# Hyena filter window loading and its wait on VectorE, with the placement of the Sqrt table load on ScalarE, in the two-layer trunk

A Trainium2 kernel in raw Bass, reviewed for correctness before it was run.

## The reference

~~~python
import math
import jax, jax.numpy as jnp
from jax import lax
import numpy as np
D_MODEL = 1024
BATCH = 1
SEQ = 256
DEPTH = 2
DEC_BATCH = 1
DEC_SEQ = 512
PAST_LEN = 128
N_MEM = 256
HY_WIDTH = 512
HY_CONV = 3
HY_EMB = 33
HY_BANDS = (HY_EMB - 1) // 2
HY_ORDER = 64
HY_DECAY_TARGET = 1e-2
HY_FAST_PCT = 0.3
HY_SLOW_PCT = 1.5
SSM_WIDTH = 512
SSM_HEAD_DIM = 64
SSM_HEADS = SSM_WIDTH // SSM_HEAD_DIM
SSM_GROUPS = 2
SSM_STATE = 128
SSM_CONV = 5
SSM_CHUNK = 128
BC_WIDTH = SSM_GROUPS * SSM_STATE
XBC_WIDTH = SSM_WIDTH + 2 * BC_WIDTH
MIX_WIDTH = HY_WIDTH + SSM_WIDTH
IN_WIDTH = 3 * HY_WIDTH + SSM_WIDTH + XBC_WIDTH + 2 * SSM_HEADS
XA_HEADS = 4
XA_HEAD_DIM = D_MODEL // XA_HEADS
D_FF = 4 * D_MODEL
EPS = 1e-5
kernel_name = "hyena_ssd_parallel_encoder"
f32 = jnp.float32
def rmsnorm(x, w):
    xf = x.astype(f32)
    y = xf * lax.rsqrt(jnp.mean(xf * xf, axis=-1, keepdims=True) + EPS) * w.astype(f32)
    return y.astype(x.dtype)
def centred_dwconv(x, w, b):
    K = w.shape[0]
    pad = K // 2
    L = x.shape[1]
    xp = jnp.pad(x, ((0, 0), (pad, pad), (0, 0)))
    return sum(xp[:, k:k + L] * w[k] for k in range(K)) + b
def hyena_filters(L, fw1, fb1, fw2, fb2, fw3, fb3, freq):
    t = jnp.linspace(0.0, 1.0, L, dtype=f32)[:, None]
    w = (2.0 * math.pi / L) * jnp.arange(L, dtype=f32)[:, None]
    f = jnp.linspace(1e-4, HY_BANDS - 1, HY_BANDS, dtype=f32)[None, :]
    feats = jnp.concatenate([t, jnp.cos(f * w), -jnp.sin(f * w)], axis=-1)
    fr = freq.astype(f32)
    h = jnp.sin(fr * (feats @ fw1.astype(f32) + fb1.astype(f32)))
    h = jnp.sin(fr * (h @ fw2.astype(f32) + fb2.astype(f32)))
    h = (h @ fw3.astype(f32) + fb3.astype(f32)).reshape(L, 2, HY_WIDTH)
    max_decay = math.log(HY_DECAY_TARGET) / HY_FAST_PCT
    min_decay = math.log(HY_DECAY_TARGET) / HY_SLOW_PCT
    deltas = jnp.abs(jnp.linspace(min_decay, max_decay, HY_WIDTH, dtype=f32))
    h = h * jnp.exp(-t * deltas)[:, None, :]
    return h[:, 0], h[:, 1]
def bidir_long_conv(u, h_fwd, h_bwd):
    L = u.shape[1]
    k = jnp.concatenate([h_fwd, jnp.zeros((1, h_fwd.shape[1]), f32), h_bwd[:0:-1]], axis=0)
    kf = jnp.fft.rfft(k, n=2 * L, axis=0)
    uf = jnp.fft.rfft(u.astype(f32), n=2 * L, axis=1)
    return jnp.fft.irfft(uf * kf[None], n=2 * L, axis=1)[:, :L]
def segsum_exp(a):
    q = a.shape[-1]
    cs = jnp.cumsum(a, axis=-1)
    diff = cs[..., :, None] - cs[..., None, :]
    mask = jnp.tril(jnp.ones((q, q), dtype=bool))
    return jnp.where(mask, jnp.exp(jnp.where(mask, diff, 0.0)), 0.0)
def ssd_scan(x, dt, A, B, C):
    b, l, h, p = x.shape
    g, n = B.shape[2], B.shape[3]
    r = h // g
    q = SSM_CHUNK
    c = l // q
    xd = (x.astype(f32) * dt[..., None]).reshape(b, c, q, g, r, p)
    dA = (dt * A.astype(f32)).reshape(b, c, q, g, r).transpose(0, 3, 4, 1, 2)
    Bc = B.astype(f32).reshape(b, c, q, g, n)
    Cc = C.astype(f32).reshape(b, c, q, g, n)
    a_cs = jnp.cumsum(dA, axis=-1)
    Lmat = segsum_exp(dA)
    cb = jnp.einsum("bclgn,bcsgn->bgcls", Cc, Bc)
    y_diag = jnp.einsum("bgrcls,bcsgrp->bclgrp", cb[:, :, None] * Lmat, xd)
    decay_states = jnp.exp(a_cs[..., -1:] - a_cs)
    states = jnp.einsum("bcsgn,bgrcs,bcsgrp->bcgrpn", Bc, decay_states, xd)
    chunk_decay = jnp.exp(a_cs[..., -1])
    def step(hstate, inp):
        s, d = inp
        return hstate * d[..., None, None] + s, hstate
    h0 = jnp.zeros((b, g, r, p, n), f32)
    _, prev = lax.scan(step, h0, (jnp.moveaxis(states, 1, 0), jnp.moveaxis(chunk_decay, -1, 0)))
    prev = jnp.moveaxis(prev, 0, 1)
    y_off = jnp.einsum("bclgn,bcgrpn,bgrcl->bclgrp", Cc, prev, jnp.exp(a_cs))
    return (y_diag + y_off).reshape(b, l, h, p)
def hybrid_mixer(u, p, i):
    b, L, _ = u.shape
    proj = u @ p["w_in"][i]
    o1 = 3 * HY_WIDTH
    o2 = o1 + SSM_WIDTH
    o3 = o2 + XBC_WIDTH
    hy = centred_dwconv(proj[..., :o1], p["hy_conv_w"][i], p["hy_conv_b"][i])
    x0, x1, v = jnp.split(hy, 3, axis=-1)
    h_fwd, h_bwd = hyena_filters(L, p["hy_fw1"][i], p["hy_fb1"][i], p["hy_fw2"][i], p["hy_fb2"][i],
                                 p["hy_fw3"][i], p["hy_fb3"][i], p["hy_sin_freq"][i])
    z = (v * x1).astype(f32)
    z = bidir_long_conv(z, h_fwd, h_bwd) + z * p["hy_bias"][i].astype(f32)
    y_hy = rmsnorm(x0.astype(f32) * z, p["hy_norm"][i])
    gate = proj[..., o1:o2]
    xbc = jax.nn.silu(centred_dwconv(proj[..., o2:o3], p["ssm_conv_w"][i], p["ssm_conv_b"][i]))
    xs = xbc[..., :SSM_WIDTH].reshape(b, L, SSM_HEADS, SSM_HEAD_DIM)
    Bm = xbc[..., SSM_WIDTH:SSM_WIDTH + BC_WIDTH].reshape(b, L, SSM_GROUPS, SSM_STATE)
    Cm = xbc[..., SSM_WIDTH + BC_WIDTH:].reshape(b, L, SSM_GROUPS, SSM_STATE)
    dt = jax.nn.softplus(proj[..., o3:].astype(f32).reshape(b, L, 2, SSM_HEADS)
                         + p["ssm_dt_bias"][i].astype(f32))
    A = -jnp.exp(p["ssm_A_log"][i].astype(f32))
    y_f = ssd_scan(xs, dt[:, :, 0], A[0], Bm, Cm)
    y_b = ssd_scan(xs[:, ::-1], dt[:, ::-1, 1], A[1], Bm[:, ::-1], Cm[:, ::-1])[:, ::-1]
    y_ssm = y_f + y_b + xs.astype(f32) * p["ssm_D"][i].astype(f32)[:, None]
    y_ssm = rmsnorm(y_ssm.reshape(b, L, SSM_WIDTH) * jax.nn.silu(gate.astype(f32)), p["ssm_norm"][i])
    y = jnp.concatenate([y_hy, y_ssm], axis=-1).astype(u.dtype)
    return y @ p["w_out"][i]
def memory_cross_attention(u, mem_n, w_q, w_kv, w_o):
    b, L, _ = u.shape
    m = mem_n.shape[1]
    q = (u @ w_q).reshape(b, L, XA_HEADS, XA_HEAD_DIM)
    kv = (mem_n @ w_kv).reshape(b, m, 2, XA_HEADS, XA_HEAD_DIM)
    k, v = kv[:, :, 0], kv[:, :, 1]
    s = jnp.einsum("bqhd,bkhd->bhqk", q.astype(f32), k.astype(f32)) * (XA_HEAD_DIM ** -0.5)
    a = jax.nn.softmax(s, axis=-1)
    o = jnp.einsum("bhqk,bkhd->bqhd", a, v.astype(f32)).reshape(b, L, D_MODEL).astype(u.dtype)
    return o @ w_o
def trunk(x, mem, p):
    for i in range(DEPTH):
        x = x + hybrid_mixer(rmsnorm(x, p["norm_mix"][i]), p, i).astype(x.dtype)
        x = x + memory_cross_attention(rmsnorm(x, p["norm_xattn"][i]), rmsnorm(mem, p["norm_mem"][i]),
                                       p["w_q"][i], p["w_kv"][i], p["w_o"][i]).astype(x.dtype)
        hdn = rmsnorm(x, p["norm_mlp"][i]) @ p["w_up"][i]
        x = x + (jnp.square(jax.nn.relu(hdn)) @ p["w_down"][i]).astype(x.dtype)
    return rmsnorm(x, p["norm_final"])
def setup_inputs(seed: int = 0) -> dict:
    key = jax.random.key(seed)
    ks = iter(jax.random.split(key, 40))
    def nrm(shape, scale):
        return scale * jax.random.normal(next(ks), shape, f32)
    def gain(shape):
        return 1.0 + nrm(shape, 0.02)
    dt0 = jnp.exp(jax.random.uniform(next(ks), (DEPTH, 2, SSM_HEADS), f32, math.log(1e-3), math.log(1e-1)))
    dt_bias = dt0 + jnp.log(-jnp.expm1(-dt0))
    a_log = jnp.log(jax.random.uniform(next(ks), (DEPTH, 2, SSM_HEADS), f32, 1.0, 16.0))
    return {
        "x_prompt": nrm((BATCH, SEQ, D_MODEL), 1.0),
        "x_sample": nrm((DEC_BATCH, DEC_SEQ, D_MODEL), 1.0),
        "mem_prompt": nrm((BATCH, N_MEM, D_MODEL), 1.0),
        "mem_sample": nrm((DEC_BATCH, N_MEM, D_MODEL), 1.0),
        "norm_mix": gain((DEPTH, D_MODEL)),
        "w_in": nrm((DEPTH, D_MODEL, IN_WIDTH), D_MODEL ** -0.5),
        "hy_conv_w": nrm((DEPTH, HY_CONV, 3 * HY_WIDTH), HY_CONV ** -0.5),
        "hy_conv_b": nrm((DEPTH, 3 * HY_WIDTH), 0.02),
        "hy_fw1": nrm((DEPTH, HY_EMB, HY_ORDER), HY_EMB ** -0.5),
        "hy_fb1": nrm((DEPTH, HY_ORDER), 0.02),
        "hy_fw2": nrm((DEPTH, HY_ORDER, HY_ORDER), HY_ORDER ** -0.5),
        "hy_fb2": nrm((DEPTH, HY_ORDER), 0.02),
        "hy_fw3": nrm((DEPTH, HY_ORDER, 2 * HY_WIDTH), HY_ORDER ** -0.5),
        "hy_fb3": nrm((DEPTH, 2 * HY_WIDTH), 0.02),
        "hy_sin_freq": gain((DEPTH, HY_ORDER)),
        "hy_bias": nrm((DEPTH, HY_WIDTH), 0.1),
        "hy_norm": gain((DEPTH, HY_WIDTH)),
        "ssm_conv_w": nrm((DEPTH, SSM_CONV, XBC_WIDTH), SSM_CONV ** -0.5),
        "ssm_conv_b": nrm((DEPTH, XBC_WIDTH), 0.02),
        "ssm_dt_bias": dt_bias,
        "ssm_A_log": a_log,
        "ssm_D": gain((DEPTH, SSM_HEADS)),
        "ssm_norm": gain((DEPTH, SSM_WIDTH)),
        "w_out": nrm((DEPTH, MIX_WIDTH, D_MODEL), MIX_WIDTH ** -0.5),
        "norm_xattn": gain((DEPTH, D_MODEL)),
        "norm_mem": gain((DEPTH, D_MODEL)),
        "w_q": nrm((DEPTH, D_MODEL, D_MODEL), D_MODEL ** -0.5),
        "w_kv": nrm((DEPTH, D_MODEL, 2 * D_MODEL), D_MODEL ** -0.5),
        "w_o": nrm((DEPTH, D_MODEL, D_MODEL), D_MODEL ** -0.5),
        "norm_mlp": gain((DEPTH, D_MODEL)),
        "w_up": nrm((DEPTH, D_MODEL, D_FF), D_MODEL ** -0.5),
        "w_down": nrm((DEPTH, D_FF, D_MODEL), D_FF ** -0.5),
        "norm_final": gain((D_MODEL,)),
    }
def reference(x_prompt, x_sample, mem_prompt, mem_sample, norm_mix, w_in, hy_conv_w, hy_conv_b,
              hy_fw1, hy_fb1, hy_fw2, hy_fb2, hy_fw3, hy_fb3, hy_sin_freq, hy_bias, hy_norm,
              ssm_conv_w, ssm_conv_b, ssm_dt_bias, ssm_A_log, ssm_D, ssm_norm, w_out,
              norm_xattn, norm_mem, w_q, w_kv, w_o, norm_mlp, w_up, w_down, norm_final):
    p = dict(norm_mix=norm_mix, w_in=w_in, hy_conv_w=hy_conv_w, hy_conv_b=hy_conv_b,
             hy_fw1=hy_fw1, hy_fb1=hy_fb1, hy_fw2=hy_fw2, hy_fb2=hy_fb2, hy_fw3=hy_fw3, hy_fb3=hy_fb3,
             hy_sin_freq=hy_sin_freq, hy_bias=hy_bias, hy_norm=hy_norm,
             ssm_conv_w=ssm_conv_w, ssm_conv_b=ssm_conv_b, ssm_dt_bias=ssm_dt_bias, ssm_A_log=ssm_A_log,
             ssm_D=ssm_D, ssm_norm=ssm_norm, w_out=w_out,
             norm_xattn=norm_xattn, norm_mem=norm_mem, w_q=w_q, w_kv=w_kv, w_o=w_o,
             norm_mlp=norm_mlp, w_up=w_up, w_down=w_down, norm_final=norm_final)
    y_prompt = trunk(x_prompt, mem_prompt, p)
    y_sample = trunk(x_sample, mem_sample, p)
    return (y_prompt, y_sample)
_drawn_inputs = setup_inputs
def setup_inputs(seed=0):
    import zlib
    import numpy as np
    out = dict(_drawn_inputs(seed))
    spreads = {}
    factors = {'hy_sin_freq': 3.323,
     'hy_norm': 3.898,
     'ssm_D': 8.0,
     'ssm_norm': 3.972,
     'norm_xattn': 8.0,
     'norm_mem': 8.0,
     'norm_mlp': 2.688,
     'norm_final': 2.743}
    for name, (base, spread) in spreads.items():
        noise = np.random.default_rng([zlib.crc32(name.encode()), seed]).standard_normal(out[name].shape)
        drawn = base * np.exp(spread * noise) if base else spread * noise
        out[name] = __import__('jax').numpy.asarray(drawn.astype(out[name].dtype))
    for name, factor in factors.items():
        out[name] = (out[name] * factor).astype(out[name].dtype)
    return out
~~~

## The kernel before

This version failed with a semaphore race:

~~~text
SemaphoreRace: DVE (I-13700) waits for semaphore $149 windows_in >= 16, which can be met by SP (I-226) (incremented it to 16) and also by SP (I-228) (incremented it to 48): on hardware the wait may pass after either.
~~~

Parts that the change does not touch are left out, as marked.

~~~python
from contextlib import ExitStack
import numpy as np
import concourse.bass as bass
from concourse import mybir
F32 = mybir.dt.float32
F32R = mybir.dt.float32r
ALU = mybir.AluOpType
ACT = mybir.ActivationFunctionType
AX = mybir.AxisListType
P = 128
DEPTH = 2
D = 1024
KT = D // P
LP, LS = 256, 512
T = LP + LS
TT = T // P
NMEM = 256
M2 = 2 * NMEM
HY = 512
SSM = 512
HEADS = 8
GROUPS = 2
XH = 4
XD = D // XH
QUARTERS = 4
EPS = 1e-5
NEG = -1e30
SEQS = ((0, 2), (2, 6))
SEGS = ((0, LP), (LP, T))
C_IN, C_GATE, C_OUT, C_V0, C_K, C_V1, C_Q, C_O, C_MLP = 0, 20, 24, 32, 36, 44, 48, 56, 64
CH = C_MLP + 16 * QUARTERS
AHEAD = 2
T_IN, T_OUT, T_K, T_Q, T_O, T_MLP = 0, 20, 28, 36, 44, 52
TILES = T_MLP + 64
N_FEAT, N_WIN, N_FWD, N_INV = 0, 1, 4, 10
DFT = N_INV + 3
_off = 0
PAR = {}
# ... lines 39 to 44 left out
NPAR = _off
CONST = {n: i * P for i, n in enumerate(("ident", "upper", "lower", "maskf", "maskb", "ones"))}
# ... lines 47 to 50 left out
NCONST = CONST["head"] + 4
TWO_PI = 2 * np.pi
PI_PARTS = []
# ... lines 54 to 59 left out
ROUND = 1.5 * 2 ** 23
V_LAYER = 286
# ... lines 62 to 68 left out
def build_trunk(nc, xT, memT, wstream, dft, fw3, params, consts, yT):
    ctx = ExitStack()
    with ctx:
        def sem(name):
            return ctx.enter_context(nc.semaphore(name))
        BASE = 16512
        TB = 4 * KT * T
# ... lines 76 to 89 left out
        X = place("X", [P, KT, T], oX)
# ... lines 91 to 165 left out
        G = [ctx.enter_context(nc.psum_tensor(f"G{i}", [P, 1024], F32)) for i in range(2)]
        M = [ctx.enter_context(nc.psum_tensor(f"M{i}", [P, 1024], F32)) for i in range(2)]
        MB = [M[0][:, 0:512], M[0][:, 512:1024], M[1][:, 0:512], M[1][:, 512:1024]]
        GB = [G[0][:, 0:512], G[0][:, 512:1024], G[1][:, 0:512], G[1][:, 512:1024]]
# ... lines 170 to 196 left out
        conv_x, silu_d = sem("conv_for_silu"), sem("silu_done")
        gate_mm, gate_ev, win_in = sem("gate_product"), sem("gate_evacuated"), sem("windows_in")
        f_mm, f_arg, f_sin = sem("filter_product"), sem("filter_arg"), sem("filter_sin")
        f_h, z_rdy, fw3_r = sem("filter_ready"), sem("z_ready"), sem("fw3_split")
# ... lines 201 to 223 left out
        NORMS = 5
# ... lines 225 to 230 left out
        STEPS = ((0, 2, 3), (1, 5, 4), (0, 3, 4), (1, 4, 3), (0, 4, 5), (1, 3, 2), (0, 0, 1), (1, 1, 0))
        STARTS = (0, 1, 6, 7)
        NS = len(STEPS)
        TILE_ORDER = (0, 1, 4, 5, 2, 3)
        Z_TILES = (((3, 5), (2, 4)), ((3, 5), (2, 4)), ((0,), (1,)), ((1,), (0,)), ((2,), (5,)), ((4,), (3,)))
        K_BANKS, S_BANK, O_BANK = ((MB[0], MB[1]), (MB[2], MB[3])), MB[0], MB[1]
        Z_BANKS = ((GB[0], GB[1]), (GB[2], GB[3]))
        INV_SAMPLE = MB
        INV_PROMPT = [GB[j // 2][:, (j % 2) * 256:(j % 2) * 256 + 256] for j in range(4)]
        Y_BANKS = (GB[0], GB[1])
        B_BANKS = (MB[0], MB[1], MB[0])
# ... lines 242 to 247 left out
        def _(sp):
# ... lines 249 to 261 left out
            with sp.Fori(0, DEPTH) as L:
# ... lines 263 to 268 left out
                for k in range(2):
                    c = L * CH + C_GATE + 2 + k
                    if k == 1:
                        sp.wait_ge(chunk_used, L * CH + (C_GATE + 2))
                        for n in range(3):
                            sp.dma_start(win[:, n, :], dft[N_WIN + n]).then_inc(win_in, 16)
                    sp.wait_ge(hi_done, c * 2 + 2)
                    sp.dma_start(raw[:, k, :], wstream[c + AHEAD]).then_inc(raw_in[k], 16)
# ... lines 277 to 314 left out
        def _(act):
# ... lines 316 to 330 left out
                act.activation(sq[:, 0:T], X[:, m, :], ACT.Square).then_inc(sq_done, 1)
            def std(value, cols=TT, load=False):
                if load:
                    act.preload_act_table(ACT.Sqrt)
                act.wait_ge(st_var, value)
                act.activation(stat[:, 1, 0:cols], stat[:, 0, 0:cols], ACT.Sqrt).then_inc(st_std, 1)
            for m in range(KT):
                if m in (0, 2):
                    act.wait_ge(raw_in[m // 2], 16)
                    split(m // 2)
                if m == 0:
                    act.wait_ge(s_cst, 16)
                if m % 2 == 0:
                    act.wait_ge(x_in[m // 2], 16)
                act.activation(A_hi[:, m, :], X[:, m, :], ACT.Copy, scale=c_("g_first", m, m + 1)).then_inc(g_hi, 1)
            for m in range(KT):
                act.activation(x_sq[:, m, :], X[:, m, :], ACT.Square).then_inc(pre_sq, 1)
            with act.Fori(0, DEPTH) as L:
                act.wait_ge(s_par, L * 16 + 16)
                act.activation(wdt_hi[:, :], par_("wdt", 0, 128), ACT.Copy).then_inc(wdt_h, 1)
                act.activation(negA[:, :], par_("alog", 0, 16), ACT.Exp).then_inc(wdt_h, 1)
                for j in range(20):
                    high_part(L, C_IN + j)
                    if j == 8:
                        act.wait_ge(cum_t, L + 1)
                        act.activation(cumT[:, :, :], MB[2][:, 128:384].rearrange("p (d l) -> p d l", d=2),
                                       ACT.Copy).then_inc(cum_hi, 1)
                    if j == 0:
                        std(L * NORMS + 1, TT, True)
                    if j in (6, 7):
                        for t in ((0, 1, 2, 3), (4, 5))[j - 6]:
                            act.wait_ge(x_t, L * 9 + (t + 1))
                            act.activation(xtok[:, t, :], MB[t % 4], ACT.Copy).then_inc(x_c, 1)
                    if j < 8:
                        dst = xsf[:, j, :] if j < 4 else bcf[:, j - 4, :]
                        act.wait_ge(conv_x, L * 8 + (j + 1))
                        act.activation(dst[:, 0:LP], tap[j % 2][:, 0:LP], ACT.Silu).then_inc(silu_d, 1)
                        act.activation(dst[:, LP:T], tap[j % 2][:, LP + 2:T + 2], ACT.Silu).then_inc(silu_d, 1)
                    if j == 2:
                        act.wait_ge(f_arg, L * 2 + 1)
                        act.activation(acc[0:64, 0:T], acc[0:64, 0:T], ACT.Sin).then_inc(f_sin, 1)
                    if j == 4:
                        act.wait_ge(dt_abs, L + 1)
                        act.activation(dte, dte, ACT.Exp).then_inc(dt_ex, 1)
                        act.wait_ge(f_arg, L * 2 + 2)
                        act.activation(acc[0:64, 0:T], acc[0:64, 0:T], ACT.Sin).then_inc(f_sin, 1)
                    if j == 7:
                        act.wait_ge(cum_c, L + 1)
                        act.activation(ecum[:, :, :, :], cum[:, :, :, :], ACT.Exp).then_inc(cum_e, 1)
                        act.activation(wst[:, :, :, :], wst[:, :, :, :], ACT.Exp).then_inc(cum_e, 1)
                        act.activation(dec[:, :, :, :], dec[:, :, :, :], ACT.Exp).then_inc(cum_e, 1)
                    if j >= 8:
                        n = j - 8
                        act.wait_ge(ssd_mm, L * 12 + (n + 1))
                        if n >= 2:
                            act.wait_ge(ssd_w, L * 12 + (n - 1))
                        act.activation(cbs[:, n % 2, :], MB[0][:, 0:P], ACT.Copy).then_inc(cb_c, 1)
                        t, g = n // 2, n % 2
                        for d in range(2):
                            for h in range(4):
                                ins = act.activation(expd[2 * (n % 2) + d][:, h, :], MB[2 + d][:, h * P:(h + 1) * P], ACT.Exp,
                                                     bias=ncum[:, d, t, 4 * g + h:4 * g + h + 1])
                            ins.then_inc(ssd_e, 1)
                def copy_b(i):
                    act.wait_ge(x_t, L * 9 + (7 + i))
                    act.activation(btok[:, 2 * i:2 * i + 2, :, :], B_BANKS[i].rearrange("p (t g n) -> p t g n", t=2, g=2),
                                   ACT.Copy).then_inc(x_c, 1)
                def first_state(s):
                    act.wait_ge(st_mm, L * 8 + (s + 1))
                    act.activation(hst[:, STEPS[s][0], :], S_BANK, ACT.Copy).then_inc(h_up, 1)
                def gates(t):
                    if t < TT - 1:
                        act.wait_ge(gate_mm, L * (TT - 1) + (t + 1))
                    else:
                        act.wait_ge(chunk_used, L * CH + (C_GATE + 4))
                    act.activation(gate[:, t, :], gate_bank(t), ACT.Silu, scale=rcol[:, t:t + 1]).then_inc(gate_ev, 1)
                def copy_z(t):
                    act.wait_ge(z_t, L * TT + t + 1)
                    act.activation(ztok[:, t, :], MB[t % 4], ACT.Copy).then_inc(z_c, 1)
                def copy_k(j, part):
                    act.wait_ge(fk_mm, L * 12 + (2 * j + part + 1))
                    act.activation(spec[:, TILE_ORDER[j], part, :], K_BANKS[j % 2][part], ACT.Copy).then_inc(k_cp, 1)
                def scale_y(t):
                    act.activation(ysum[:, t, :], ysum[:, t, :], ACT.Copy, scale=stat[:, 2, t:t + 1]).then_inc(ys_n, 1)
                def copy_y(t):
                    act.wait_ge(ys_t, L * TT + t + 1)
                    act.activation(ysf[:, :, t * P:(t + 1) * P], Y_BANKS[t % 2].rearrange("p (j t) -> p j t", j=4),
                                   ACT.Copy).then_inc(ys_c, 1)
                def copy_odd(n, dst, banks):
                    act.wait_ge(inv_mm, L * 5 + (3, 5)[n])
                    half = dst.shape[2]
                    for j in range(4):
                        act.activation(dst[:, j, :], banks[j][:, half:2 * half], ACT.Copy).then_inc(q_cp, 1)
                act.preload_act_table(ACT.Silu)
                high_part(L, C_GATE)
                for i in range(3):
                    copy_b(i)
                first_state(0)
                first_state(1)
                high_part(L, C_GATE + 1)
                high_part(L, C_GATE + 2)
                act.wait_ge(ssd_y, L * 12 + 12)
                gates(0)
                gates(1)
                first_state(6)
                gates(2)
                first_state(7)
                for t in (3, 4, 5):
                    gates(t)
                high_part(L, C_GATE + 3)
                for t in range(TT):
                    copy_z(t)
                    act.wait_ge(yg_r, L * TT + t + 1)
                    act.activation(gate[:, t, :], ysum[:, t, :], ACT.Square,
                                   accum_out=stat[:, 2, t:t + 1]).then_inc(yg_s, 1)
                    act.wait_ge(yg_s, L * TT + t + 1)
                act.preload_act_table(ACT.Sqrt)
                act.wait_ge(ys_v, L + 1)
                act.activation(stat[:, 1, 0:TT], stat[:, 3, 0:TT], ACT.Sqrt).then_inc(ys_q, 1)
                act.wait_ge(ys_r, L + 1)
                scale_y(0)
                scale_y(1)
                copy_k(0, 0)
                scale_y(2)
                scale_y(3)
                copy_k(0, 1)
                scale_y(4)
                scale_y(5)
                copy_k(1, 0)
                copy_y(0)
                copy_y(1)
                copy_k(1, 1)
                copy_y(2)
                copy_y(3)
                act.wait_ge(nyq_mm, L + 1)
                act.activation(acc[0:1, 0:HY], GB[2][0:1, :], ACT.Copy).then_inc(nyq, 1)
                act.activation(acc[32:33, 0:HY], GB[3][0:1, :], ACT.Copy).then_inc(nyq, 1)
                copy_y(4)
                copy_y(5)
                for j in range(2, 6):
                    for part in range(2):
                        copy_k(j, part)
                act.wait_ge(ys_c, L * TT + TT)
                for j in range(4):
                    act.activation(A_hi[:, j, :], ysf[:, j, :], ACT.Copy, scale=par_("snorm", j)).then_inc(ys_hi, 1)
                copy_odd(0, q_prompt, INV_PROMPT)
                for n, (a, b) in ((0, SEGS[0]), (4, SEGS[1])):
                    if n:
                        copy_odd(1, q_sample, INV_SAMPLE)
                    for j in range(4):
                        act.wait_ge(yh_r, L * 8 + (n + j + 1))
                        act.activation(yh_sq[j][:, a:b], yf[:, j, a:b], ACT.Square).then_inc(yh_s, 1)
                std(L * NORMS + 2)
                for j in range(4):
                    act.wait_ge(yh_n, L * 4 + j + 1)
                    act.activation(A_hi[:, 4 + j, :], yf[:, j, :], ACT.Copy).then_inc(yh_hi, 1)
                for m in range(KT):
                    high_part(L, C_OUT + m)
                    gained(m, (psum_free, L * TILES + (T_OUT + m + 3)), B_hi, par_("g_xa", m), L * 24 + m)
                    act.wait_ge(mem_in[m % 2], L * 64 + 16 * (m // 2 + 1))
                    act.activation(m_hi[:, m, :], mraw[:, m % 2, :], ACT.Copy, scale=par_("g_mem", m)).then_inc(m_hid, 1)
                    if m >= 2:
                        act.wait_ge(mem_s, L * KT + (m - 1))
                    act.activation(mem_sq[:, m % 2, :], mraw[:, m % 2, :], ACT.Square).then_inc(mem_q, 1)
                for m in range(16):
                    high_part(L, C_V0 + m)
                    if m in (3, 15):
                        h = m // 15
                        if h == 0:
                            std(L * NORMS + 3, 4)
                            act.wait_ge(st_rc, L * NORMS + 3)
                        for t in range(4):
                            act.activation(vt[:, t, h * 512:(h + 1) * 512], MB[t], ACT.Copy,
                                           scale=rmem[:, t:t + 1]).then_inc(v_ev, 1)
                def exps(h):
                    for i in range(3):
                        act.wait_ge(sc_max, L * 12 + (3 * h + i + 1))
                        if h >= 2:
                            act.wait_ge(p_t, L * 12 + (3 * (h - 2) + i + 1))
                        for t in (2 * i, 2 * i + 1):
                            act.activation(prob[h % 2][:, t, :], sc_bank(t), ACT.Exp, bias=stat[:, 2, t:t + 1],
                                           scale=1.0 / 16.0, accum_out=stat[:, 3, t:t + 1]).then_inc(p_exp, 1)
                for m in range(8):
                    if m == 7:
                        act.preload_act_table(ACT.Exp)
                        exps(0)
                    high_part(L, C_Q + m)
                    if m == 0:
                        std(L * NORMS + 4)
                for h in range(XH):
                    for i in range(3):
                        act.wait_ge(p_t, L * 12 + (3 * h + i + 1))
                        if h >= 2 and i == 0:
                            act.wait_ge(o_mm, L * 8 + 2 * (h - 1))
                        act.activation(probT[h % 2][:, :, i * 256:(i + 1) * 256],
                                       tr_bank(i).rearrange("p (k t) -> p k t", k=2), ACT.Copy).then_inc(p_tc, 1)
                    if h + 1 < XH:
                        exps(h + 1)
                    for i in range(2):
                        act.wait_ge(o_mm, L * 8 + (2 * h + i + 1))
                        act.activation(B_hi[:, 2 * h + i, :], G[i][:, 256:1024], ACT.Copy).then_inc(o_hi, 1)
                for m in range(KT):
                    high_part(L, C_O + m)
                    gained(m, (psum_free, L * TILES + (T_O + m + 3)), A_hi, par_("g_mlp", m), L * 24 + (8 + m))
                def mlp_up(Lq, Lt, Lh, q0):
                    for m in range(8):
                        s = (m + 2) % AHEAD
                        act.wait_ge(raw_in[s], Lq * (16 // AHEAD) + 16 * ((m + 2) // AHEAD + 1))
                        split(s, Lq + m)
                        if q0 and m == 0:
                            std(L * NORMS + 5, TT, True)
                        act.wait_ge(psum_free, Lt + (m + 3))
                        act.activation(hidf[m % 2][:, :], relu[m % 2][:, :], ACT.Square).then_inc(h_sq, 1)
                        act.wait_ge(h_sq, Lh + (m + 1))
                        act.activation(B_hi[:, m, :], hidf[m % 2][:, :], ACT.Copy).then_inc(h_hi, 1)
                def mlp_down(Lq, last):
                    for m in range(8):
                        s = (m + 10) % AHEAD
                        act.wait_ge(raw_in[s], Lq * (16 // AHEAD) + 16 * ((m + 10) // AHEAD + 1))
                        split(s, Lq + (m + 8))
                        if last:
                            gained(m, (psum_free, L * TILES + (T_MLP + 56 + m + 3)), A_hi, par_("g_next", m), L * 24 + (16 + m))
                mlp_up(L * CH + C_MLP, L * TILES + T_MLP, L * 32, True)
                mlp_down(L * CH + C_MLP, False)
                with act.Fori(1, QUARTERS - 1) as q:
                    Lq = L * CH + q * 16 + C_MLP
                    mlp_up(Lq, L * TILES + q * 16 + T_MLP, L * 32 + q * 8, False)
# ... lines 558 to 988 left out
        def _(dve):
# ... lines 990 to 1044 left out
            with dve.Fori(0, DEPTH) as L:
# ... lines 1046 to 1124 left out
                link(ts(p_, s_, 1.0 / 19, None, ALU.mult))
                for k in range(17, 1, -2):
                    link(stt(out=p_, in0=p_, scalar=1.0 / k, in1=s_, op0=ALU.add, op1=ALU.mult))
                link(stt(out=p_, in0=p_, scalar=1.0, in1=e_, op0=ALU.add, op1=ALU.mult))
                link(ts(x_, x_, 0.0, None, ALU.max))
                link(stt(out=dt_[:, :, :, :].rearrange("p d c h -> p (d c h)"), in0=p_, scalar=2.0, in1=x_,
                         op0=ALU.mult, op1=ALU.add))
                link(ts(negA[:, :], negA[:, :], -1.0, None, ALU.mult))
                for d in range(2):
                    ins = tt(dA[:, d, :, :], dt_[:, d, :, :],
                             negA[:, 8 * d:8 * d + 8].rearrange("p (c h) -> p c h", c=1).to_broadcast([P, TT, HEADS]), ALU.mult)
                    ins.then_inc(cum_in, 1)
                def over(col, n, c):
                    return col.rearrange("p (h c) -> p h c", c=1).to_broadcast([P, n, c])
                flat = lambda a: a[:, :, :, :].rearrange("p d c h -> p (d c h)")
                dve.tensor_copy(ident_r[:, :], ident).then_inc(tab_r, 1)
                dve.tensor_copy(mask_r[:, :, :].rearrange("p d l -> p (d l)"), c_("maskf", 0, 2 * P)).then_inc(tab_r, 1)
                dve.tensor_copy(group_r[:, :], c_("group", 0, 12)).then_inc(tab_r, 1)
                link(dve.memset(cum2[:, :, :], 0.0))
                project(6)
                project(7)
                dve.wait_ge(cum_mm, L + 1)
                for d in range(2):
                    for part in range(2):
                        link(dve.tensor_copy(cum2[:, d, part * 64:part * 64 + 48], MB[2][:, d * 48:(d + 1) * 48]))
                link(dve.tensor_copy(flat(cum), MB[2][:, 0:96]))
                link(ts(flat(ncum), flat(cum), -1.0, None, ALU.mult))
                link(tt(flat(wst), MB[3][:, 0:96], flat(cum), ALU.subtract))
                dve.tensor_copy(flat(dec), MB[3][:, 0:96]).then_inc(cum_c, 1)
                dve.wait_ge(cum_c, L + 1)
                dve.wait_ge(cum_hi, L + 1)
                link(tt(cumT[64:128, :, :], MB[2][64:128, 128:384].rearrange("p (d l) -> p d l", d=2), f(cumT[64:128, :, :]),
                        ALU.subtract))
                for d in range(2):
                    tt(wide[:, d, :, :], f(cumT[:, d:d + 1, :]).to_broadcast([P, 4, P]),
                       c_("head", 0, 4).rearrange("p (h l) -> p h l", l=1).to_broadcast([P, 4, P]), ALU.mult).then_inc(wide_r, 1)
                def weights(n):
                    t, g = n // 2, n % 2
                    e0, e1 = expd[2 * (n % 2)], expd[2 * (n % 2) + 1]
                    dve.wait_ge(ssd_e, L * 24 + (2 * n + 2))
                    link(tt(e0[:, :, :], e0[:, :, :], over(dt_[:, 0, t, 4 * g:4 * g + 4], 4, P), ALU.mult))
                    link(tt(e1[:, :, :], e1[:, :, :], over(dt_[:, 1, t, 4 * g:4 * g + 4], 4, P), ALU.mult))
                    link(tt(e0[:, :, :], e0[:, :, :], e1[:, :, :], ALU.add))
                    if n >= 2:
                        dve.wait_ge(ssd_y, L * 12 + (n - 1))
                    tt(wmat[n % 2][:, :, :], e0[:, :, :],
                       cbs[:, n % 2:n % 2 + 1, :].to_broadcast([P, 4, P]),
                       ALU.mult).then_inc(ssd_w, 1)
                    dve.wait_ge(ssd_w, L * 12 + (n + 1))
                def take(n):
                    t, g = n // 2, n % 2
                    y = ysum[:, t, 256 * g:256 * (g + 1)]
                    y3, x3 = (a.rearrange("p (h c) -> p h c", h=4) for a in (y, xtok[:, t, 256 * g:256 * (g + 1)]))
                    link(tt(y3, x3, over(par_("D", 4 * g, 4), 4, 64), ALU.mult))
                    dve.wait_ge(ssd_y, L * 12 + (n + 1))
                    tt(y, y, MB[1][:, 0:256], ALU.add).then_inc(ssd_yf, 1)
                for n in range(12):
                    project(8 + n)
                    if n:
                        take(n - 1)
                    weights(n)
                take(11)
                def pair(a, b):
                    link(tt(a, a, b, ALU.add))
                    return stt(out=b, in0=b, scalar=-2.0, in1=a, op0=ALU.mult, op1=ALU.add)
                dve.wait_ge(cum_e, L * 3 + 3)
                link(tt(flat(wst), flat(wst), flat(dt_), ALU.mult))
                def heads(a):
                    return a.rearrange("p (h c) -> p h c", h=HEADS)
                def weighted(s):
                    d, t, _ = STEPS[s]
                    tt(heads(xw[s % 2][:, :]), heads(xtok[:, t, :]), over(wst[:, d, t, :], HEADS, 64),
                       ALU.mult).then_inc(xw_r, 1)
                def update(s):
                    d, t, _ = STEPS[s]
                    dve.wait_ge(st_mm, L * 8 + (s + 1))
                    h = hst[:, d, :]
                    if s not in STARTS:
                        link(tt(heads(h), heads(h), over(dec[:, d, t, :], HEADS, 64), ALU.mult))
                        tt(h, h, S_BANK, ALU.add).then_inc(h_up, 1)
                        dve.wait_ge(h_up, L * 8 + (s + 1))
                def take_off(s):
                    d, _, t = STEPS[s]
                    dve.wait_ge(off_mm, L * 8 + (s + 1))
                    tt(heads(tmp[:, :]), heads(O_BANK), over(ecum[:, d, t, :], HEADS, 64), ALU.mult).then_inc(off_f, 1)
                    dve.wait_ge(off_f, L * 8 + (s + 1))
                    tt(ysum[:, t, :], ysum[:, t, :], tmp[:, :], ALU.add).then_inc(off_add, 1)
                    dve.wait_ge(off_add, L * 8 + (s + 1))
                weighted(0)
                weighted(1)
                zs = zf[:, :, LP:T].rearrange("p j (s c) -> p j s c", s=4)
                zp = zf[:, :, 0:LP].rearrange("p j (s c) -> p j s c", s=2)
                link(pair(zs[:, :, 0, :], zs[:, :, 3, ::-1]))
                link(pair(zs[:, :, 2, :], zs[:, :, 1, ::-1]))
                link(pair(zs[:, :, 0, :], zs[:, :, 2, :]))
                link(pair(zs[:, :, 3, :], zs[:, :, 1, :]))
                pair(zp[:, :, 0, :], zp[:, :, 1, ::-1]).then_inc(fold_z, 1)
                dve.wait_ge(fw3_in, L * 48 + 48)
                tt(fw3_sum, fw3_fwd, fw3_bwd, ALU.add).then_inc(fw3_r, 1)
                dve.wait_ge(fw3_r, L * 2 + 1)
                tt(fw3_dif, fw3_fwd, fw3_bwd, ALU.subtract).then_inc(fw3_r, 1)
                for s in range(NS):
                    update(s)
                    if s + 2 < NS:
                        weighted(s + 2)
                    if s >= 1:
                        take_off(s - 1)
                take_off(NS - 1)
                for i, t in enumerate((2, 3, 4, 5, 0, 1)):
                    dve.wait_ge(f_mm, L * 8 + (3 + i))
                    if i % 2 == 0:
                        dve.wait_ge(win_in, L * 48 + 16 * (i // 2 + 1))
                    part = win[:, i // 2, (i % 2) * HY:(i % 2 + 1) * HY]
                    ins = tt(hpm[:, t, :, :], G[1 - i % 2][:, :].rearrange("p (a b) -> p a b", a=2),
                             part.rearrange("p (a b) -> p a b", a=1).to_broadcast([P, 2, HY]), ALU.mult)
                    if t in (0, 2):
                        link(ins)
                        ins = tt(hpm[0:1, t, 0, :], hpm[0:1, t, 0, :], hpm[0:1, t, 1, :], ALU.add)
                    ins.then_inc(f_h, 1)
                    dve.wait_ge(gate_ev, L * TT + (i + 1))
                    tt(ysum[:, i, :], ysum[:, i, :], gate[:, i, :], ALU.mult).then_inc(yg_r, 1)
                dve.wait_ge(f_h, L * TT + TT)
                link(tt(sq[:, 0:HY], hpm[:, 2, 0, :], hpm[:, 3, 0, :], ALU.add))
                link(tt(sq[:, 0:HY], sq[:, 0:HY], hpm[:, 4, 0, :], ALU.add))
                tt(sq[:, 0:HY], sq[:, 0:HY], hpm[:, 5, 0, :], ALU.add).then_inc(alt_r, 1)
                tt(rbc[:, 0:HY], hpm[:, 0, 0, :], hpm[:, 1, 0, :], ALU.add).then_inc(alt_r, 1)
                dve.wait_ge(yg_s, L * TT + TT)
                ts(stat[:, 3, 0:TT], stat[:, 2, 0:TT], 1.0 / SSM, EPS, ALU.mult, ALU.add).then_inc(ys_v, 1)
                dve.wait_ge(ys_q, L + 1)
                dve.reciprocal(stat[:, 2, 0:TT], stat[:, 1, 0:TT]).then_inc(ys_r, 1)
                def spectrum(j):
                    bk, tile = Z_BANKS[j % 2], TILE_ORDER[j]
                    re, im, v, w = spec[:, tile, 0, :], spec[:, tile, 1, :], rbc[:, 0:HY], sq[:, 0:HY]
                    dve.wait_ge(fw_mm, L * 6 + (j + 1))
                    dve.wait_ge(k_cp, L * 12 + (2 * j + 2))
                    if tile in (2, 4):
                        link(dve.memset(im[0:1, :], 0.0))
                    link(tt(w, bk[0], re, ALU.mult))
                    if tile in (2, 4):
                        r = 32 * (tile // 2 - 1)
                        link(dve.tensor_copy(re[0:1, :], acc[r:r + 1, 0:HY]))
                    link(tt(v, bk[1], re, ALU.mult))
                    link(tt(re, bk[1], im, ALU.mult))
                    link(tt(re, w, re, ALU.subtract))
                    link(tt(im, bk[0], im, ALU.mult))
                    tt(im, im, v, ALU.add).then_inc(bank_f, 1)
                    dve.wait_ge(bank_f, L * 6 + (j + 1))
                dve.wait_ge(fk_mm, L * 12 + 4)
                pair(hpm[:, 2:4, :, :], hpm[:, 4:6, :, :]).then_inc(fold_h, 1)
                dve.wait_ge(nyq, L * 2 + 2)
                for j in range(6):
                    spectrum(j)
                def hyena(a, b, banks, odd, n):
                    half = (b - a) // 2
                    for j in range(4):
                        z = yf[:, j, a:b]
                        dve.wait_ge(q_cp, L * 8 + ((j // 2 + 1) * 2 if n == 0 else n + j + 1))
                        link(tt(z[:, 0:half], banks[j][:, 0:half], odd[:, j, :], ALU.add))
                        link(tt(z[:, 2 * half - 1:half - 1:-1], banks[j][:, 0:half], odd[:, j, :], ALU.subtract))
                        tt(z, z, x0f[:, j, a:b], ALU.mult).then_inc(yh_r, 1)
                        if n and j >= 2:
                            hyena_sum(a, b, n, j - 1)
                def hyena_sum(a, b, n, j):
                    dve.wait_ge(yh_s, L * 8 + (n + j + 1))
                    ins = tt(acc[:, a:b], yh_sq[0][:, a:b] if j == 1 else acc[:, a:b], yh_sq[j][:, a:b], ALU.add)
                    if j < 3:
                        link(ins)
                    else:
                        ins.then_inc(yh_a, 1)
                def low_y(j):
                    dve.wait_ge(ys_hi, L * 4 + (j + 1))
                    stt(out=A_lo[:, j, :], in0=ysf[:, j, :], scalar=par_("snorm", j), in1=f(A_hi[:, j, :]),
                        op0=ALU.mult, op1=ALU.subtract).then_inc(y_rdy, 1)
                dve.wait_ge(inv_mm, L * 5 + 2)
                low_y(0)
                low_y(1)
                hyena(0, LP, INV_PROMPT, q_prompt, 0)
                dve.wait_ge(inv_mm, L * 5 + 4)
                low_y(2)
                low_y(3)
                for j in range(1, 4):
                    hyena_sum(0, LP, 0, j)
                hyena(LP, T, INV_SAMPLE, q_sample, 4)
                hyena_sum(LP, T, 4, 3)
                variance(L * NORMS + 2, TT, 1.0 / HY)
                one_over(L * NORMS + 2, rcol)
                dve.wait_ge(st_bc, L * NORMS + 2)
                def scaled(j):
                    stt(out=yf[:, j, :], in0=yf[:, j, :], scalar=par_("hnorm", j), in1=M[1][:, 256:1024],
                        op0=ALU.mult, op1=ALU.mult).then_inc(yh_n, 1)
                scaled(0)
                for j in range(4):
                    if j + 1 < 4:
                        scaled(j + 1)
                    dve.wait_ge(yh_hi, L * 4 + (j + 1))
                    tt(A_lo[:, 4 + j, :], yf[:, j, :], f(A_hi[:, 4 + j, :]), ALU.subtract).then_inc(y_rdy, 1)
                for m in range(KT):
                    residual(L * CH + (C_OUT + m), L * TILES + (T_OUT + m), m % 2, m, xb, par_("g_xa", m), xg_att,
                             L * 24 + (8 + m), L * 24 + m)
                    dve.wait_ge(mem_q, L * KT + (m + 1))
                    if m == 0:
                        dve.tensor_copy(mem_acc[:, :], mem_sq[:, 0, :]).then_inc(mem_s, 1)
                    else:
                        tt(mem_acc[:, :], mem_acc[:, :], mem_sq[:, m % 2, :], ALU.add).then_inc(mem_s, 1)
                    dve.wait_ge(mem_s, L * KT + (m + 1))
                    dve.wait_ge(m_hid, L * KT + (m + 1))
                    stt(out=m_lo[:, m, :], in0=mraw[:, m % 2, :], scalar=par_("g_mem", m), in1=f(m_hi[:, m, :]),
                        op0=ALU.mult, op1=ALU.subtract).then_inc(m_lod, 1)
                variance(L * NORMS + 3, 4, 1.0 / D, GB[0])
                one_over(L * NORMS + 3, rmem, 4)
                dve.wait_ge(st_bc, L * NORMS + 3)
                spread(L * 4 + 2, rmem_bc, GB[0])
                for j in range(8):
                    dve.wait_ge(chunk_used, L * CH + (C_K + j + 1))
                    tt(kf[:, j, :], G[j % 2][:, 512:1024], rmem_bc[:, :], ALU.mult).then_inc(psum_free, 1)
                def maximum(h, i):
                    dve.wait_ge(sc_mm, L * 12 + (3 * h + i + 1))
                    two = slice(2 * i, 2 * i + 2)
                    link(dve.tensor_reduce(stat[:, 0, two], MB[i].rearrange("p (t k) -> p t k", t=2), AX.X, ALU.max))
                    ts(stat[:, 2, two], stat[:, 0, two], -1.0 / 16.0, None, ALU.mult).then_inc(sc_max, 1)
                def normalise(h, i):
                    dve.wait_ge(p_exp, L * 24 + (6 * h + 2 * i + 2))
# ... lines 1347 to 1538 left out
def kernel(**inputs):
# ... lines 1540 to 1552 left out
    args = [nc.dram_tensor(n, a.shape, F32, kind="ExternalInput").ap() for n, a in arrays.items()]
    yT = nc.dram_tensor("yT", (D, T), F32, kind="ExternalOutput").ap()
# ... lines 1555 to 1559 left out
~~~

## The change

The three window tiles for the Hyena filters are fetched together by SP, and VectorE now waits once for the complete set before its six filter-times-window products. One wait on the full count of `win_in` replaces three staged waits, because the three DMAs may finish in any order. On ScalarE, the Sqrt table is preloaded before the loop of z copies and gate squares instead of after it. The load then runs while that loop waits on other engines and leaves the path from `ys_v` to the SSM norm's square root.

~~~diff
--- before.py
+++ after.py
@@ -437,15 +437,15 @@
                 first_state(7)
                 for t in (3, 4, 5):
                     gates(t)
                 high_part(L, C_GATE + 3)
+                act.preload_act_table(ACT.Sqrt)
                 for t in range(TT):
                     copy_z(t)
                     act.wait_ge(yg_r, L * TT + t + 1)
                     act.activation(gate[:, t, :], ysum[:, t, :], ACT.Square,
                                    accum_out=stat[:, 2, t:t + 1]).then_inc(yg_s, 1)
                     act.wait_ge(yg_s, L * TT + t + 1)
-                act.preload_act_table(ACT.Sqrt)
                 act.wait_ge(ys_v, L + 1)
                 act.activation(stat[:, 1, 0:TT], stat[:, 3, 0:TT], ACT.Sqrt).then_inc(ys_q, 1)
                 act.wait_ge(ys_r, L + 1)
                 scale_y(0)
@@ -1231,10 +1231,10 @@
                         take_off(s - 1)
                 take_off(NS - 1)
                 for i, t in enumerate((2, 3, 4, 5, 0, 1)):
                     dve.wait_ge(f_mm, L * 8 + (3 + i))
-                    if i % 2 == 0:
-                        dve.wait_ge(win_in, L * 48 + 16 * (i // 2 + 1))
+                    if i == 0:
+                        dve.wait_ge(win_in, L * 48 + 48)
                     part = win[:, i // 2, (i % 2) * HY:(i % 2 + 1) * HY]
                     ins = tt(hpm[:, t, :, :], G[1 - i % 2][:, :].rearrange("p (a b) -> p a b", a=2),
                              part.rearrange("p (a b) -> p a b", a=1).to_broadcast([P, 2, HY]), ALU.mult)
                     if t in (0, 2):
~~~

## The check

The check is the build for the chip, then a run in the instruction-level simulator with its race detector on. The run must end, and the outputs must be finite and agree with the reference within bounds. The ways it can end:

A. it passes
B. a data race: two accesses to the same memory (SBUF, PSUM or DRAM) that nothing orders, a PSUM bank conflict among them
C. a semaphore race: a wait that different increments can meet, or an increment or clear that is not ordered with a wait and can change what the wait sees
D. deadlock or hang: instructions wait on each other for ever, whether the build finds the cycle, the simulator stops, or the run times out
E. NaN or inf turns up in an output or on the way
F. wrong values: finite, but they differ from the reference by more than the check allows
G. a read of memory that was never written or still holds another tile's data, or an access out of bounds
H. the build refuses the kernel: no space, an operand or instruction that the hardware rules do not allow, or a check of the builder such as low-precision accumulation
I. the chip stops the program with an error

## The review, before the run

**`win_in` counts.** SP issues three DMAs per layer, each with `.then_inc(win_in, 16)`, all at `k == 1`. The semaphore therefore ends layer 0 at 48 and layer 1 at 96.

The earlier waits were for 16, 32 and 48. Three DMAs in flight on one semaphore need not land in order, and the Trainium skill's DMA page says an intermediate value does not tell which bytes have landed. The reported race was of that kind.

The new wait is `L * 48 + 48`, which is 48 and then 96. Neither value can be reached until all three DMAs of that layer have given their full increment, whichever is last. The same form, `dve.wait_ge(fw3_in, L * 48 + 48)`, stands earlier in the same VectorE stream and was not reported.

**Increments of the next layer.** The layer-1 DMAs sit behind `sp.wait_ge(chunk_used, L * CH + (C_GATE + 2))`, which is 128 + 22 = 150. TensorE gets there only after the layer-0 mixer, attention and MLP. That work depends on `f_h`, which VectorE raises after reading `win`. So neither the layer-0 wait nor the reads can meet layer-1 increments or writes.

**Reads of `win`.** `part = win[:, i // 2, ...]` covers slots 0 to 2 over i = 0..5. All six reads follow the i = 0 wait in VectorE program order, so dropping the waits at i = 2 and i = 4 removes no ordering.

**Deadlock.** Waiting for 48 at i = 0 would hang only if a later window DMA needed VectorE progress past i = 0. It does not: the three `dma_start` calls run back to back after one `chunk_used` wait, before SP waits on `hi_done`. The earlier report also shows the count reaching 48 in layer 0.

**Sqrt preload.** It now follows `gates(5)` and `high_part(L, C_GATE + 3)`, so the last Silu is already issued. Between the preload and the Sqrt only `copy_z` (Copy) and `ACT.Square` run.

The code already runs Copy and Square after a Sqrt preload: `scale_y`, `copy_k` and the `yh_sq` squares come before `std(L * NORMS + 2)`, which does no preload. The preload touches no tensor or semaphore, and ScalarE's waits keep their order.

**Square loop.** `gate[:, t, :]` is overwritten by ScalarE only after `yg_r` reaches `L * TT + t + 1`, and VectorE raises that after reading the gate. `accum_out` into `stat[:, 2, t]` is read by VectorE after `yg_s` reaches `L * TT + TT`. Six increments per layer match TT = 6.

**Other counts nearby.**
- `f_mm` is awaited at 3 to 8 of 8 per layer.
- `gate_ev` is awaited at 1 to 6 of 6.
- `f_h` gets six increments; in the `t in (0, 2)` cases it is attached to the second instruction, after `link`.
- `q_cp` gets eight per layer; waits of 2, 2, 4, 4 and then 5 to 8 agree.

**Shapes and numerics.** The window slices, broadcasts and arithmetic are unchanged. Moving the preload changes no function or value.

**Least trust.** The placement of `win` in SBUF is not shown. The buffer is 12 KiB per partition and may lie over memory used in the SSD phase, while the DMA is gated by `chunk_used` at 22. A leftover use there would be a data race that this change does not address. The earlier run had already landed all three layer-0 DMAs when it stopped, with no such complaint, which is reassuring but not conclusive. Code after that stop was not exercised by that run, and the TensorE program cannot be seen.

Chances: A 78%, B 7%, C 6%, D 3%, E 1%, F 3%, G 1%, H 1%, I 0%.

Forecast: A.

## The result

The version passed the check. It also gave the right result on a Trainium2 chip.

## Why

**The window wait.** The version before stopped with `windows_in >= 16`, which could be met by I-226 (incrementing to 16) and also by I-228 (incrementing to 48). SP issues three DMAs back to back, each with `.then_inc(win_in, 16)`. A wait for the first 16 therefore does not say which tile has landed, while VectorE then reads slot 0 of `win`.

The new line is `dve.wait_ge(win_in, L * 48 + 48)` under `if i == 0`. A layer adds exactly 3 × 16 = 48, so the semaphore stands at 48 after layer 0 and 96 after layer 1. The values waited for are the same two. Each is reached only when every window DMA of that layer has given its whole increment, so the order of arrival no longer matters.

The earlier try and this one decide the point. The staged wait was reported, and the wait on the whole count passed.

**The waits that went away.** The waits at i = 2 and i = 4 are gone. All six products come after the i = 0 wait on the same engine, and that wait covers slots 0, 1 and 2.

**No new cycle.** The old wait at i = 0 already needed the first window DMA. All three sit behind the same `sp.wait_ge(chunk_used, L * CH + (C_GATE + 2))`, with no other wait between them. Asking for 48 needs no further progress from any compute engine.

**The next layer.** CH is 64 + 16 × 4 = 128, so the layer-1 DMAs wait for `chunk_used` at 128 + 22 = 150. In layer 0, VectorE passes `dve.wait_ge(f_h, L * TT + TT)` before it raises `ys_v`, and ScalarE waits for `ys_v` before it goes on to layer 1. If a chunk counts as used only after ScalarE has split it, the window reads of layer 0 are finished before `win` is refilled. The lines that raise `chunk_used` are left out, so this link rests on its name and on the pass.

**The table load.** `act.preload_act_table(ACT.Sqrt)` now follows `gates(5)` and `high_part(L, C_GATE + 3)`. Up to the Sqrt, ScalarE issues only Copy and Square there. Both already ran between this preload and `std(L * NORMS + 2)` in the version before, in `scale_y`, `copy_k` and the `yh_sq` squares. The preload carries no semaphore and names no tensor.

**Slips that could have broken it (not run).**
- Waiting for 48 without `L * 48` would let layer 1 through on layer 0's count, with the new windows perhaps still in flight.
- Waiting once for `L * 48 + 16` would keep the reported race and leave slots 1 and 2 unguarded.
- Waiting for more than 48 in layer 0 would hang, because the further increments come only in layer 1.
- Placing the preload before `gates(t)` would put Silu after the Sqrt load. Whether that gives wrong values or only another load is not shown.

**Not settled.** Both edits were tested together, so no run isolates the preload, and no timing is shown. What else uses the memory of `win` is in lines left out. The pass, with the right result on the chip, is the only evidence that its reuse is ordered.

## On a chip

A simulator pass may leave open the order in which DMAs really land and whether each function finds its table. The first rests on the Trainium skill's page "DMA: Bandwidth & Descriptors", by which two DMAs in flight on one semaphore can fill each other's count, and the second on its page "ScalarE: Activation LUTs", by which a function missing from the active set gives a wrong result without a fault, though a pass of the compiler back end normally puts the needed load before each activation. Here the result on a Trainium2 chip was right as well.

## The review in hindsight

The forecast was right. The deciding step was: "Neither value can be reached until all three DMAs of that layer have given their full increment, whichever is last." It was backed by the count of 48 per layer and by the layer-1 gate at 150.

The deadlock step was also sound, though a shorter argument was in the code: the old wait at i = 0 already depended on the same `chunk_used` gate, so the new one adds no dependency on a compute engine.

One link was stated more firmly than the visible code allows: "TensorE gets there only after the layer-0 mixer, attention and MLP." The TensorE program is left out. The visible chain runs from `f_h` through `ys_v` to ScalarE, and still needs the meaning of `chunk_used`. The doubt about the placement of `win` was fairly left open and did not come true.

## What to carry to other kernels

When several DMAs in flight add to one semaphore, wait only for the sum of all of them, or give each its own semaphore; an intermediate count names no particular transfer. After merging staged waits, check three things: the total per loop trip, the offset by trip, and what holds back the next trip's increments and refill. When a table preload is moved, list every activation between its new place and the function it serves, and check that none needs another set.
